# Dense feed-forward stage of layer 0: earlier placement of the layer-1 modulation accumulation on the vector engine, and per-k-tile start of the first gate matmul

A Trainium2 kernel in raw Bass, reviewed for correctness before it was run.

## The reference

~~~python
import math
import jax
import jax.numpy as jnp
from jax import lax
import numpy as np
D_MODEL = 1024
BATCH = 1
SEQ = 256
DEPTH = 2
GRID_W = 64
CTX_LEN = 256
HEAD_DIM = 64
ROPE_THETA = 10000.0
NORM_EPS = 1e-6
Q_BLOCK = 128
NEG_INF = -1e30
ADA_CHUNKS = 6
NA_HEADS = 8
NA_WIN_H = 8
NA_WIN_W = 16
DIFF_HEADS = 4
DIFF_V_DIM = 2 * HEAD_DIM
GQA_Q_HEADS = 8
GQA_KV_HEADS = 2
GQA_GROUP = GQA_Q_HEADS // GQA_KV_HEADS
MLA_HEADS = 8
MLA_NOPE = 64
MLA_ROPE = 32
MLA_QK = MLA_NOPE + MLA_ROPE
MLA_V = 64
MLA_Q_RANK = 256
MLA_KV_RANK = 128
D_FF = 2816
N_EXPERTS = 8
TOP_K = 2
D_FF_EXPERT = 3584
MOE_BLOCK = 128
N_EVEN = (DEPTH + 1) // 2
N_ODD = DEPTH // 2
EVEN_COLS = (NA_HEADS * HEAD_DIM, NA_HEADS * HEAD_DIM, NA_HEADS * HEAD_DIM,
             DIFF_HEADS * 2 * HEAD_DIM, DIFF_HEADS * 2 * HEAD_DIM, DIFF_HEADS * DIFF_V_DIM)
ODD_COLS = (GQA_Q_HEADS * HEAD_DIM, GQA_KV_HEADS * HEAD_DIM, GQA_KV_HEADS * HEAD_DIM,
            MLA_Q_RANK, MLA_KV_RANK, MLA_ROPE)
EVEN_IN = sum(EVEN_COLS)
ODD_IN = sum(ODD_COLS)
EVEN_SPLITS = tuple(int(s) for s in np.cumsum(EVEN_COLS)[:-1])
ODD_SPLITS = tuple(int(s) for s in np.cumsum(ODD_COLS)[:-1])
EVEN_OUT = NA_HEADS * HEAD_DIM + DIFF_HEADS * DIFF_V_DIM
ODD_OUT = GQA_Q_HEADS * HEAD_DIM + MLA_HEADS * MLA_V
kernel_name = 'hybrid_na_diff_gqa_mla_moe_dit'
def rms_norm(x, g):
    xf = x.astype(jnp.float32)
    y = xf * lax.rsqrt(jnp.mean(xf * xf, axis=-1, keepdims=True) + NORM_EPS)
    return (y * g.astype(jnp.float32)).astype(x.dtype)
def modulate(h, shift, scale):
    return h * (1.0 + scale) + shift
def rope_1d(x, pos):
    half = x.shape[-1] // 2
    freqs = ROPE_THETA ** (-jnp.arange(half, dtype=jnp.float32) / half)
    ang = pos.astype(jnp.float32)[:, None] * freqs[None, :]
    cos = jnp.cos(ang).astype(x.dtype)
    sin = jnp.sin(ang).astype(x.dtype)
    x1, x2 = x[..., :half], x[..., half:]
    return jnp.concatenate([x1 * cos - x2 * sin, x1 * sin + x2 * cos], axis=-1)
def rope_2d(x, rows, cols):
    half = x.shape[-1] // 2
    return jnp.concatenate([rope_1d(x[..., :half], rows), rope_1d(x[..., half:], cols)], axis=-1)
def split_heads(t, n_heads, d):
    B, S, _ = t.shape
    return t.reshape(B, S, n_heads, d).transpose(0, 2, 1, 3)
def merge_heads(o):
    B, S = o.shape[0], o.shape[-2]
    return jnp.moveaxis(o, -2, 1).reshape(B, S, -1)
def over_query_blocks(fn, q):
    *lead, S, d = q.shape
    nb = S // Q_BLOCK
    qb = jnp.moveaxis(q.reshape(*lead, nb, Q_BLOCK, d), -3, 0)
    ob = jnp.moveaxis(lax.map(fn, qb), 0, -3)
    return ob.reshape(*ob.shape[:-3], S, ob.shape[-1])
def softmax_attend(q, k, v, scale):
    s = jnp.einsum('bhgqd,bhkd->bhgqk', q, k).astype(jnp.float32) * scale
    p = jax.nn.softmax(s, axis=-1).astype(v.dtype)
    return jnp.einsum('bhgqk,bhkd->bhgqd', p, v)
def diff_attend(q, k, v, lam, scale):
    s = jnp.einsum('bhmqd,bhmkd->bhmqk', q, k).astype(jnp.float32) * scale
    p = jax.nn.softmax(s, axis=-1)
    pd = (p[:, :, 0] - lam * p[:, :, 1]).astype(v.dtype)
    return jnp.einsum('bhqk,bhkd->bhqd', pd, v)
def neighbourhood_attention(q, k, v, k_ctx, v_ctx, rpb, scale):
    B, H, S, d = q.shape
    rows_n = S // GRID_W
    kh = min(NA_WIN_H, rows_n)
    qg = q.reshape(B, H, rows_n, GRID_W, d)
    kg = k.reshape(B, H, rows_n, GRID_W, d)
    vg = v.reshape(B, H, rows_n, GRID_W, d)
    col = jnp.arange(GRID_W)
    c0 = jnp.clip(col - NA_WIN_W // 2, 0, GRID_W - NA_WIN_W)
    col_in = (col[None, :] >= c0[:, None]) & (col[None, :] < c0[:, None] + NA_WIN_W)
    mask = jnp.broadcast_to(col_in[:, None, :], (GRID_W, kh, GRID_W)).reshape(GRID_W, kh * GRID_W)
    dc = jnp.clip(col[None, :] - col[:, None], -(NA_WIN_W - 1), NA_WIN_W - 1) + NA_WIN_W - 1
    n_lat = kh * GRID_W
    def one_row(r):
        r0 = jnp.clip(r - kh // 2, 0, rows_n - kh)
        kb = lax.dynamic_slice_in_dim(kg, r0, kh, axis=2).reshape(B, H, n_lat, d)
        vb = lax.dynamic_slice_in_dim(vg, r0, kh, axis=2).reshape(B, H, n_lat, d)
        qr = lax.dynamic_index_in_dim(qg, r, axis=2, keepdims=False)
        dr = r0 + jnp.arange(kh) - r + NA_WIN_H - 1
        bias = rpb[:, dr[None, :, None], dc[:, None, :]].reshape(H, GRID_W, n_lat)
        s_lat = jnp.einsum('bhqd,bhkd->bhqk', qr, kb).astype(jnp.float32) * scale + bias.astype(jnp.float32)
        s_lat = jnp.where(mask, s_lat, NEG_INF)
        s_ctx = jnp.einsum('bhqd,bhkd->bhqk', qr, k_ctx).astype(jnp.float32) * scale
        p = jax.nn.softmax(jnp.concatenate([s_lat, s_ctx], axis=-1), axis=-1).astype(v.dtype)
        return (jnp.einsum('bhqk,bhkd->bhqd', p[..., :n_lat], vb)
                + jnp.einsum('bhqk,bhkd->bhqd', p[..., n_lat:], v_ctx))
    o = lax.map(one_row, jnp.arange(rows_n))
    return jnp.moveaxis(o, 0, 2).reshape(B, H, S, d)
def even_project(t, w_in, na_q_g, na_k_g, diff_q_g, diff_k_g):
    B, S, _ = t.shape
    qa, ka, va, qb, kb, vb = jnp.split(t @ w_in, EVEN_SPLITS, axis=-1)
    qa = rms_norm(split_heads(qa, NA_HEADS, HEAD_DIM), na_q_g)
    ka = rms_norm(split_heads(ka, NA_HEADS, HEAD_DIM), na_k_g)
    va = split_heads(va, NA_HEADS, HEAD_DIM)
    qb = rms_norm(qb.reshape(B, S, DIFF_HEADS, 2, HEAD_DIM).transpose(0, 2, 3, 1, 4), diff_q_g)
    kb = rms_norm(kb.reshape(B, S, DIFF_HEADS, 2, HEAD_DIM).transpose(0, 2, 3, 1, 4), diff_k_g)
    vb = split_heads(vb, DIFF_HEADS, DIFF_V_DIM)
    return qa, ka, va, qb, kb, vb
def even_mixer(h, hc, w_in, w_out, na_q_g, na_k_g, na_rpb, diff_q_g, diff_k_g,
               lq1, lk1, lq2, lk2, subln_g, layer_idx, need_ctx):
    S = h.shape[1]
    pos = jnp.arange(S)
    rows, cols = pos // GRID_W, pos % GRID_W
    scale = HEAD_DIM ** -0.5
    lam_init = 0.8 - 0.6 * math.exp(-0.3 * layer_idx)
    lam = (jnp.exp(jnp.sum(lq1.astype(jnp.float32) * lk1.astype(jnp.float32)))
           - jnp.exp(jnp.sum(lq2.astype(jnp.float32) * lk2.astype(jnp.float32))) + lam_init)
    qa, ka, va, qb, kb, vb = even_project(h, w_in, na_q_g, na_k_g, diff_q_g, diff_k_g)
    qca, kca, vca, qcb, kcb, vcb = even_project(hc, w_in, na_q_g, na_k_g, diff_q_g, diff_k_g)
    out_a = neighbourhood_attention(qa, ka, va, kca, vca, na_rpb, scale)
    qb = rope_2d(qb, rows, cols)
    kb = rope_2d(kb, rows, cols)
    kb_all = jnp.concatenate([kb, kcb], axis=3)
    vb_all = jnp.concatenate([vb, vcb], axis=2)
    out_b = over_query_blocks(lambda qi: diff_attend(qi, kb_all, vb_all, lam, scale), qb)
    out_b = rms_norm(out_b, subln_g) * (1.0 - lam_init)
    y = jnp.concatenate([merge_heads(out_a), merge_heads(out_b)], axis=-1) @ w_out
    if not need_ctx:
        return y, None
    oca = softmax_attend(qca[:, :, None], kca, vca, scale)[:, :, 0]
    ocb = rms_norm(diff_attend(qcb, kcb, vcb, lam, scale), subln_g) * (1.0 - lam_init)
    yc = jnp.concatenate([merge_heads(oca), merge_heads(ocb)], axis=-1) @ w_out
    return y, yc
def odd_project(t, w_in, gqa_q_g, gqa_k_g, cq_g, w_uq, ckv_g, w_ukv, mla_q_g, mla_k_g):
    B, S, _ = t.shape
    qc, kc, vc, cq, ckv, kr = jnp.split(t @ w_in, ODD_SPLITS, axis=-1)
    qc = rms_norm(qc.reshape(B, S, GQA_KV_HEADS, GQA_GROUP, HEAD_DIM).transpose(0, 2, 3, 1, 4), gqa_q_g)
    kc = rms_norm(split_heads(kc, GQA_KV_HEADS, HEAD_DIM), gqa_k_g)
    vc = split_heads(vc, GQA_KV_HEADS, HEAD_DIM)
    qd = split_heads(rms_norm(cq, cq_g) @ w_uq, MLA_HEADS, MLA_QK)
    kv = split_heads(rms_norm(ckv, ckv_g) @ w_ukv, MLA_HEADS, MLA_NOPE + MLA_V)
    kr = jnp.broadcast_to(split_heads(kr, 1, MLA_ROPE), (B, MLA_HEADS, S, MLA_ROPE))
    kd = jnp.concatenate([kv[..., :MLA_NOPE], kr], axis=-1)
    vd = kv[..., MLA_NOPE:]
    return qc, kc, vc, rms_norm(qd, mla_q_g), rms_norm(kd, mla_k_g), vd
def odd_mixer(h, hc, w_in, w_out, gqa_q_g, gqa_k_g, cq_g, w_uq, ckv_g, w_ukv, mla_q_g, mla_k_g, need_ctx):
    S = h.shape[1]
    pos = jnp.arange(S)
    rows, cols = pos // GRID_W, pos % GRID_W
    qc, kc, vc, qd, kd, vd = odd_project(h, w_in, gqa_q_g, gqa_k_g, cq_g, w_uq, ckv_g, w_ukv, mla_q_g, mla_k_g)
    qcc, kcc, vcc, qcd, kcd, vcd = odd_project(hc, w_in, gqa_q_g, gqa_k_g, cq_g, w_uq, ckv_g, w_ukv, mla_q_g, mla_k_g)
    scale_c = HEAD_DIM ** -0.5
    qc = rope_2d(qc, rows, cols)
    kc_all = jnp.concatenate([rope_2d(kc, rows, cols), kcc], axis=2)
    vc_all = jnp.concatenate([vc, vcc], axis=2)
    out_c = over_query_blocks(lambda qi: softmax_attend(qi, kc_all, vc_all, scale_c), qc)
    scale_d = MLA_QK ** -0.5
    def rope_mla(t):
        return jnp.concatenate([t[..., :MLA_NOPE], rope_2d(t[..., MLA_NOPE:], rows, cols)], axis=-1)
    qd = rope_mla(qd)[:, :, None]
    kd_all = jnp.concatenate([rope_mla(kd), kcd], axis=2)
    vd_all = jnp.concatenate([vd, vcd], axis=2)
    out_d = over_query_blocks(lambda qi: softmax_attend(qi, kd_all, vd_all, scale_d), qd)
    y = jnp.concatenate([merge_heads(out_c), merge_heads(out_d)], axis=-1) @ w_out
    if not need_ctx:
        return y, None
    occ = softmax_attend(qcc, kcc, vcc, scale_c)
    ocd = softmax_attend(qcd[:, :, None], kcd, vcd, scale_d)
    yc = jnp.concatenate([merge_heads(occ), merge_heads(ocd)], axis=-1) @ w_out
    return y, yc
def swiglu(h, w_gate, w_up, w_down):
    return (jax.nn.silu(h @ w_gate) * (h @ w_up)) @ w_down
def moe_swiglu(h, router, w1, w3, w2):
    B, S, D = h.shape
    t = h.reshape(-1, D)
    N = t.shape[0]
    logits = (t @ router).astype(jnp.float32)
    top_val, top_idx = lax.top_k(logits, TOP_K)
    gates = jax.nn.softmax(top_val, axis=-1)
    flat_e = top_idx.reshape(-1)
    flat_tok = jnp.repeat(jnp.arange(N), TOP_K)
    flat_g = gates.reshape(-1)
    order = jnp.argsort(flat_e)
    e_sorted, tok_sorted, g_sorted = flat_e[order], flat_tok[order], flat_g[order]
    counts = jnp.bincount(flat_e, length=N_EXPERTS)
    padded = ((counts + MOE_BLOCK - 1) // MOE_BLOCK) * MOE_BLOCK
    bounds = jnp.cumsum(padded)
    pad_start = bounds - padded
    start = jnp.cumsum(counts) - counts
    dest = pad_start[e_sorted] + jnp.arange(N * TOP_K) - start[e_sorted]
    cap = (-(-(N * TOP_K) // MOE_BLOCK)) * MOE_BLOCK + N_EXPERTS * MOE_BLOCK
    nb = cap // MOE_BLOCK
    slot_tok = jnp.zeros((cap,), jnp.int32).at[dest].set(tok_sorted.astype(jnp.int32))
    slot_g = jnp.zeros((cap,), jnp.float32).at[dest].set(g_sorted)
    block_e = jnp.minimum(jnp.sum(jnp.arange(nb)[:, None] * MOE_BLOCK >= bounds[None, :], axis=1), N_EXPERTS - 1)
    xb = t[slot_tok].reshape(nb, MOE_BLOCK, D)
    def one_block(args):
        xi, e = args
        return (jax.nn.silu(xi @ w1[e]) * (xi @ w3[e])) @ w2[e]
    yb = lax.map(one_block, (xb, block_e)).reshape(cap, D)
    out = jnp.zeros_like(t).at[slot_tok].add(yb * slot_g[:, None].astype(yb.dtype))
    return out.reshape(B, S, D)
def setup_inputs(seed: int = 0) -> dict:
    key = jax.random.key(seed)
    keys = iter(jax.random.split(key, 48))
    def normal(shape, scale):
        return jax.random.normal(next(keys), shape, dtype=jnp.float32) * scale
    def gain(shape):
        return 1.0 + normal(shape, 0.05)
    D = D_MODEL
    return {
        'x': normal((BATCH, SEQ, D), 1.0),
        'c': normal((BATCH, D), 1.0),
        'ctx': normal((BATCH, CTX_LEN, D), 1.0),
        'c_ctx': normal((D,), 1.0),
        'ada_w': normal((DEPTH, D, ADA_CHUNKS * D), 0.5 * D ** -0.5),
        'ada_b': normal((DEPTH, ADA_CHUNKS * D), 0.02),
        'norm1_g': gain((DEPTH, D)),
        'norm2_g': gain((DEPTH, D)),
        'ev_w_in': normal((N_EVEN, D, EVEN_IN), D ** -0.5),
        'ev_w_out': normal((N_EVEN, EVEN_OUT, D), EVEN_OUT ** -0.5),
        'na_q_g': gain((N_EVEN, HEAD_DIM)),
        'na_k_g': gain((N_EVEN, HEAD_DIM)),
        'na_rpb': normal((N_EVEN, NA_HEADS, 2 * NA_WIN_H - 1, 2 * NA_WIN_W - 1), 0.1),
        'diff_q_g': gain((N_EVEN, HEAD_DIM)),
        'diff_k_g': gain((N_EVEN, HEAD_DIM)),
        'diff_lq1': normal((N_EVEN, HEAD_DIM), 0.1),
        'diff_lk1': normal((N_EVEN, HEAD_DIM), 0.1),
        'diff_lq2': normal((N_EVEN, HEAD_DIM), 0.1),
        'diff_lk2': normal((N_EVEN, HEAD_DIM), 0.1),
        'diff_subln_g': gain((N_EVEN, DIFF_V_DIM)),
        'ffn_w_gate': normal((N_EVEN, D, D_FF), D ** -0.5),
        'ffn_w_up': normal((N_EVEN, D, D_FF), D ** -0.5),
        'ffn_w_down': normal((N_EVEN, D_FF, D), D_FF ** -0.5),
        'od_w_in': normal((N_ODD, D, ODD_IN), D ** -0.5),
        'od_w_out': normal((N_ODD, ODD_OUT, D), ODD_OUT ** -0.5),
        'gqa_q_g': gain((N_ODD, HEAD_DIM)),
        'gqa_k_g': gain((N_ODD, HEAD_DIM)),
        'mla_cq_g': gain((N_ODD, MLA_Q_RANK)),
        'mla_w_uq': normal((N_ODD, MLA_Q_RANK, MLA_HEADS * MLA_QK), MLA_Q_RANK ** -0.5),
        'mla_ckv_g': gain((N_ODD, MLA_KV_RANK)),
        'mla_w_ukv': normal((N_ODD, MLA_KV_RANK, MLA_HEADS * (MLA_NOPE + MLA_V)), MLA_KV_RANK ** -0.5),
        'mla_q_g': gain((N_ODD, MLA_QK)),
        'mla_k_g': gain((N_ODD, MLA_QK)),
        'moe_router': normal((N_ODD, D, N_EXPERTS), D ** -0.5),
        'moe_w1': normal((N_ODD, N_EXPERTS, D, D_FF_EXPERT), D ** -0.5),
        'moe_w3': normal((N_ODD, N_EXPERTS, D, D_FF_EXPERT), D ** -0.5),
        'moe_w2': normal((N_ODD, N_EXPERTS, D_FF_EXPERT, D), D_FF_EXPERT ** -0.5),
    }
def reference(x, c, ctx, c_ctx, ada_w, ada_b, norm1_g, norm2_g,
              ev_w_in, ev_w_out, na_q_g, na_k_g, na_rpb, diff_q_g, diff_k_g,
              diff_lq1, diff_lk1, diff_lq2, diff_lk2, diff_subln_g,
              ffn_w_gate, ffn_w_up, ffn_w_down,
              od_w_in, od_w_out, gqa_q_g, gqa_k_g, mla_cq_g, mla_w_uq, mla_ckv_g, mla_w_ukv,
              mla_q_g, mla_k_g, moe_router, moe_w1, moe_w3, moe_w2):
    xc = ctx
    silu_c = jax.nn.silu(c)
    silu_cc = jax.nn.silu(c_ctx)
    for l in range(DEPTH):
        need_ctx = l < DEPTH - 1
        i = l // 2
        even = l % 2 == 0
        sh1, sc1, g1, sh2, sc2, g2 = jnp.split((silu_c @ ada_w[l] + ada_b[l])[:, None, :], ADA_CHUNKS, axis=-1)
        csh1, csc1, cg1, csh2, csc2, cg2 = jnp.split(silu_cc @ ada_w[l] + ada_b[l], ADA_CHUNKS, axis=-1)
        h = modulate(rms_norm(x, norm1_g[l]), sh1, sc1)
        hc = modulate(rms_norm(xc, norm1_g[l]), csh1, csc1)
        if even:
            y, yc = even_mixer(h, hc, ev_w_in[i], ev_w_out[i], na_q_g[i], na_k_g[i], na_rpb[i],
                               diff_q_g[i], diff_k_g[i], diff_lq1[i], diff_lk1[i], diff_lq2[i], diff_lk2[i],
                               diff_subln_g[i], l, need_ctx)
        else:
            y, yc = odd_mixer(h, hc, od_w_in[i], od_w_out[i], gqa_q_g[i], gqa_k_g[i], mla_cq_g[i], mla_w_uq[i],
                              mla_ckv_g[i], mla_w_ukv[i], mla_q_g[i], mla_k_g[i], need_ctx)
        def channel_mix(t):
            if even:
                return swiglu(t, ffn_w_gate[i], ffn_w_up[i], ffn_w_down[i])
            return moe_swiglu(t, moe_router[i], moe_w1[i], moe_w3[i], moe_w2[i])
        x = x + g1 * y
        x = x + g2 * channel_mix(modulate(rms_norm(x, norm2_g[l]), sh2, sc2))
        if need_ctx:
            xc = xc + cg1 * yc
            xc = xc + cg2 * channel_mix(modulate(rms_norm(xc, norm2_g[l]), csh2, csc2))
    return x
_drawn_inputs = setup_inputs
def setup_inputs(seed=0):
    import zlib
    import numpy as np
    out = dict(_drawn_inputs(seed))
    spreads = {}
    factors = {'norm1_g': 5.393,
     'na_q_g': 8.0,
     'na_k_g': 8.0,
     'na_rpb': 8.0,
     'diff_q_g': 6.394,
     'diff_k_g': 8.0,
     'diff_lq1': 5.249,
     'diff_lk1': 8.0,
     'diff_lq2': 5.367,
     'diff_lk2': 8.0,
     'diff_subln_g': 4.937,
     'gqa_q_g': 8.0,
     'gqa_k_g': 8.0,
     'mla_cq_g': 8.0,
     'mla_ckv_g': 8.0,
     'mla_q_g': 8.0,
     'mla_k_g': 8.0}
    for name, (base, spread) in spreads.items():
        noise = np.random.default_rng([zlib.crc32(name.encode()), seed]).standard_normal(out[name].shape)
        drawn = base * np.exp(spread * noise) if base else spread * noise
        out[name] = jnp.asarray(drawn.astype(out[name].dtype))
    for name, factor in factors.items():
        out[name] = (out[name] * factor).astype(out[name].dtype)
    return out
~~~

## The kernel before

This version passed the check below.

Parts that the change does not touch are left out, as marked.

~~~python
import math
from contextlib import ExitStack
import numpy as np
import concourse.bass as bass
from concourse import mybir
F32 = mybir.dt.float32
F32R = mybir.dt.float32r
I32 = mybir.dt.int32
ALU = mybir.AluOpType
ACT = mybir.ActivationFunctionType
AX = mybir.AxisListType
P = 128
D = 1024
KT = D // P
S_LAT = 256
S_ALL = 512
GRID_W = 64
HD = 64
NA_WIN_W = 16
NA_WIN_H = 8
ROPE_THETA = 10000.0
EPS = 1e-6
NEG = -1e30
D_FF = 2816
FT = D_FF // P
D_FFE = 3584
FTE = D_FFE // P
NE = 8
MLA_QK, MLA_NOPE, MLA_ROPE = 96, 64, 32
RPB_DR = 7
RPB_ROW = (2 * GRID_W - 1) * GRID_W
CAP = 128
ROUNDS = -(-S_LAT // CAP)
LAM_INIT = 0.8 - 0.6 * math.exp(-0.3 * 0)
RING = 4
SLOT = 4096
MRING = 3
UNIT = SLOT // 2
NU = 42
URING = 3
MCH = 21
HALF_T = (12, 10)
NUF = 4 * (FT // 2) + 4 * 8
UF = 2
FU = 1024
QF = 4
VEC = [("na_q_g", 64), ("na_k_g", 64), ("diff_q_g", 64), ("diff_k_g", 64), ("gqa_q_g", 64),
       ("gqa_k_g", 64), ("mla_cq_g", 256), ("mla_ckv_g", 128), ("mla_q_g", 96), ("mla_k_g", 96),
       ("diff_subln_g", 128), ("diff_lq1", 64), ("diff_lk1", 64), ("diff_lq2", 64), ("diff_lk2", 64)]
VEC_AT = {}
# ... lines 51 to 54 left out
VEC_N = _o
CST = [("ident", 128), ("upper", 128), ("iota", CAP), ("rope64", 256), ("rope32", 128),
       ("mask", 64), ("rank", 8)]
CST_AT = {}
# ... lines 59 to 62 left out
CST_N = _o
# ... lines 64 to 74 left out
def shape_constants():
# ... lines 76 to 88 left out
    put("mask", np.tile(np.where(inside, 0.0, NEG), (2, 1)))
    put("rank", np.broadcast_to(NE - np.arange(NE), (P, NE)))
    return c
class Chain:
    def __init__(self, eng, sem, reg=None, per=0):
        self.eng, self.sem, self.reg, self.per, self.n = eng, sem, reg, per, 0
    def after(self, ins):
        ins.then_inc(self.sem, 1)
        self.n += 1
        self.eng.wait_ge(self.sem, self.n if self.reg is None else self.reg * self.per + self.n)
def build_kernel(nc, a, out):
    with ExitStack() as ctx:
        def sb(name, shape, dt=F32):
            return ctx.enter_context(nc.sbuf_tensor(name, shape, dt))
        def sem(name):
            return ctx.enter_context(nc.semaphore(name))
# ... lines 105 to 127 left out
        with ExitStack() as scope:
            bt = scope.enter_context(nc.sbuf_tensor("bt", [P, 8, 6, GRID_W], F32))
        with ExitStack() as scope:
            fsa = scope.enter_context(nc.sbuf_tensor("fsa", [P, 3, FU], F32R))
        etab = sb("etab", [P, 3 * FU])
        with ExitStack() as early:
            ring3 = early.enter_context(nc.sbuf_tensor("ring3", [P, SLOT], F32))
            work = early.enter_context(nc.sbuf_tensor("work", [P, 16384], F32))
            hT = early.enter_context(nc.sbuf_tensor("hT", [P, KT, S_ALL], F32))
            scr = early.enter_context(nc.sbuf_tensor("scr", [P, 11, 512], F32))
        with ExitStack() as dense:
            dense.enter_context(nc.sbuf_tensor("ring3_kept", [P, SLOT], F32))
            hTl = dense.enter_context(nc.sbuf_tensor("hTl", [P, KT, S_ALL], F32R))
            hidh = dense.enter_context(nc.sbuf_tensor("hidh", [P, HALF_T[0], S_ALL], F32R))
            hidl = dense.enter_context(nc.sbuf_tensor("hidl", [P, HALF_T[0], S_ALL], F32R))
            hTh = dense.enter_context(nc.sbuf_tensor("hTh", [P, KT, S_ALL], F32R))
            dense.enter_context(nc.sbuf_tensor("scr_kept", [P, 6, 512], F32))
            fsb = dense.enter_context(nc.sbuf_tensor("fsb", [P, FU], F32R))
# ... lines 146 to 156 left out
        ps = [ctx.enter_context(nc.psum_tensor(f"ps{b}", [P, 512], F32)) for b in range(8)]
# ... lines 158 to 191 left out
        NI = ROUNDS * NE + 1
# ... lines 193 to 225 left out
        PRE = len(order)
# ... lines 227 to 309 left out
        s_out = sem("output_stored")
        def first_unit(nm, j):
            if nm == "F0":
                return 4 * j + (16 if j >= 6 else 0)
# ... lines 314 to 442 left out
        for t in range(4):
            for hh in range(2):
# ... lines 445 to 449 left out
                units["UQ"].append(dict(
                    g=at["U1", 0], lhs=[ckvT[:, t * P:(t + 1) * P]], w=[ukvw[:, hh * 512:(hh + 1) * 512]],
                    width=512, bank=b, last=(t == 3 and hh == 1),
                    copies=[(kd[:, :, 0:MLA_NOPE], pv[:, :, 0:64]),
                            (kd[:, :, MLA_NOPE:], krt[:, t, :].unsqueeze(1).to_broadcast([P, 4, 32])),
# ... lines 455 to 462 left out
        for us in units.values():
            v = na = 0
            for un in us:
                if un.get("assembled"):
                    na += 1
                    un["nth_assembled"] = na
                un["x"] = next(i for i, o in enumerate(us) if o is un)
                if un["groups"]:
                    un["v"] = v
                    v += 1
        NV = {nm: sum(1 for u in us if u["groups"]) for nm, us in units.items()}
        LAGT = 2
        def att_plan(layer):
            items, pvs, groups = [], [], []
            tiles = range(4) if layer == 0 else range(2)
            for t in tiles:
# ... lines 479 to 481 left out
                for half in range(2):
                    gp = dict(t=t, half=half)
                    if layer == 0 and half == 0:
                        for h in range(8):
                            rows = slice(64 * (h % 2), 64 * (h % 2) + 64)
# ... lines 487 to 489 left out
                            pvs.append(dict(items=[len(items) - 1], nk=nk, ob=4 + len(pvs) % 2, dv=64,
                                            v=[V0[:, kt, h * 64:h * 64 + 64] for kt in kts],
                                            dst=O0[:, t, h * 64:h * 64 + 64]))
                    elif layer == 0:
                        for h in range(4):
                            for m in range(2):
# ... lines 496 to 498 left out
                            pvs.append(dict(items=[len(items) - 2, len(items) - 1], nk=nk, ob=4 + len(pvs) % 2,
                                            dv=128, v=[V0[:, kt, 512 + h * 128:512 + h * 128 + 128] for kt in kts],
                                            dst=O0[:, t, 512 + h * 128:512 + h * 128 + 128]))
                    elif half == 0:
                        for h in range(8):
                            rows = slice(64 * (h % 2), 64 * (h % 2) + 64)
# ... lines 505 to 517 left out
                    gp["pv1"] = len(pvs)
                    gp["sub"] = layer == 0 and half == 1
                    gp["otok"] = (O0 if layer == 0 else O1)[:, t, half * 512:(half + 1) * 512]
                    groups.append(gp)
# ... lines 522 to 527 left out
            return dict(items=items, pvs=pvs, groups=groups)
        plans = {"A0": att_plan(0), "A1": att_plan(1)}
        DONE_AT = 5
        def closes(pl, i):
# ... lines 532 to 534 left out
        NSTEP = {nm: len(pl["items"]) + DONE_AT + 2 for nm, pl in plans.items()}
        block = ctx.enter_context(nc.Block())
        @block.sync
        def _(sp):
            def load(g, dst, src, wait=True):
                if g >= RING and wait:
                    sp.wait_ge(*released[g - RING])
                sp.dma_start(dst, src).then_inc(slot_full[slot_of(g)], 16)
# ... lines 543 to 546 left out
            sp.dma_start(xT[:, :, S_LAT:S_ALL], a["ctxT"].rearrange("(k p) n -> p k n", p=P)).then_inc(s_x, 16)
            square = {"A0a": (a["ada_w"][0], 0), "A0b": (a["ada_w"][0], 2048), "A1": (a["ada_w"][1], 0),
                      "W0": (a["ev_w_in"], 0), "O0": (a["ev_w_out"], 0), "W1": (a["od_w_in"], 0),
                      "O1": (a["od_w_out"], 0)}
            for g, (nm, j) in enumerate(order):
                if (nm, j) == ("W1", 2):
                    load(g, rslot(g)[:, 0:KT * 160].rearrange("p (a b) -> p a b", b=160), cols(a["od_w_in"], 1024, 160))
                elif nm in square:
                    w, c0 = square[nm]
                    load(g, slot3(g, 512), cols(w, c0 + 512 * j, 512))
                elif nm == "F0":
                    load(g, slot3(g, 256)[:, 0:KT, :], cols(a["ffn_w_gate"], 256 * j, 256))
                    load(g, slot3(g, 256)[:, KT:2 * KT, :], cols(a["ffn_w_up"], 256 * j, 256), wait=False)
                elif nm == "D0":
                    r0 = (j // 4) * HALF_T[0] * P
                    rows = slice(r0, r0 + HALF_T[j // 4] * P)
# ... lines 563 to 593 left out
        def _(pool):
# ... lines 595 to 604 left out
            def rotate(nm):
                s = proj[nm]
                for un in units[nm]:
                    if not un["groups"]:
                        continue
                    if un.get("assembled"):
                        pool.wait_ge(s["normed"], un["nth_assembled"])
                    else:
                        pool.wait_ge(s["taken"], un["x"] + 1)
                    for gr in un["groups"]:
                        nh, hd = gr["nh"], gr["hd"]
                        gb = gr["gain"].unsqueeze(1).to_broadcast([P, nh, hd])
                        if gr["rope"] is None:
                            for o in gr["outs"]:
                                ch.after(pool.tensor_tensor(o, gr["dst"], gb, ALU.mult))
# ... lines 620 to 646 left out
        def _(act):
# ... lines 648 to 670 left out
            def proj_act(nm):
                s = proj[nm]
                def squares(un):
                    v = un["v"]
                    if un.get("assembled"):
                        act.wait_ge(s["taken"], un["x"] + 1)
                    else:
# ... lines 678 to 703 left out
                for x in range(len(us) + 3):
                    if x < len(us) and us[x]["groups"]:
                        squares(us[x])
                        root(us[x])
                    if x >= 3 and us[x - 3]["groups"]:
                        store(us[x - 3])
            def att_act(nm):
                s, pl = att[nm], plans[nm]
                nst = 0
                for i in range(NSTEP[nm]):
                    if i < len(pl["items"]):
                        it = pl["items"][i]
                        act.wait_ge(s["max"], i + 1)
                        if i >= 4:
                            act.wait_ge(s["turned"], pl["items"][i - 4]["pv"] + 1)
# ... lines 719 to 758 left out
            def unit_high(u):
                g, w = unit_src[u]
                if u % 4 == 0:
                    act.wait_ge(slot_full[slot_of(g)], 16 * loads_upto(g))
                if u >= UF:
                    act.wait_ge(f_used, u - UF + 1)
                act.activation(unit_parts(u)[0], w, ACT.Copy).then_inc(f_hi, 1)
            for u in range(UF):
                unit_high(u)
            root("n01", S_ALL)
            for k in range(KT):
                for c in range(2):
                    tc = slice(c * S_LAT, (c + 1) * S_LAT)
                    act.wait_ge(norm["n01"]["scaled"], 2 * k + c + 1)
                    act.activation(hTh[:, k, tc], hraw[:, k, tc], ACT.Identity, bias=ada[:, 0, 24 + k, c:c + 1])\
                       .then_inc(norm["n01"]["ready"], 1)
            for u in range(UF, NUF + UF + 1):
                if u - UF - 1 in up_at:
                    f = up_at[u - UF - 1]
                    act.wait_ge(mul_rd, 2 + f + 1)
                    act.activation(hidh[:, kept(f), :], hbuf[f % 2], ACT.Copy).then_inc(f_hh, 1)
                if u < NUF:
                    unit_high(u)
                if u - UF in gate_at:
                    f = gate_at[u - UF]
                    act.wait_ge(f_used, u - UF + 1)
                    if f >= 2:
                        act.wait_ge(mul_rd, 2 + f - 1)
# ... lines 787 to 790 left out
            proj_act("UQ")
            att_act("A1")
            root("n11", S_LAT)
            shift("n11", 1, 1, S_LAT)
# ... lines 795 to 803 left out
            def tokens_high(n):
                for hh in range(2):
                    act.wait_ge(m_gat, hh + 1 if n is None else n * 2 + (hh + 1))
                    act.activation(xgr[:, 0, 4 * hh:4 * hh + 4, :], v3(ps[4 + hh][:, :], CAP), ACT.Copy)\
                       .then_inc(m_xh, 1)
# ... lines 809 to 812 left out
            with act.Fori(0, total) as n:
                for h in range(NU):
                    if h == 3:
                        sum_copy(n)
                    j = (h - 6) // 4
                    if h % 4 == 2 and 0 <= j < 7:
                        act.wait_ge(m_pe, n * NU + (4 * j + 4 + URING))
                        act.activation(sg[:, j % 2, :], ps[4 + 2 * (j % 2)][:, :], ACT.Silu).then_inc(m_silu, 1)
                    j = (h - 10) // 4
                    if h % 4 == 2 and 0 <= j < 7:
                        act.wait_ge(m_t, n * 7 + (j + 1))
                        act.activation(hidr[:, 0, QF * j:QF * j + QF, :], v3(ps[2 + j % 2][:, :], CAP), ACT.Copy)\
# ... lines 825 to 835 left out
        def _(dve):
# ... lines 837 to 855 left out
            adabm = adab[:, :, :].rearrange("p l m -> p (l m)")
            def acc_step(g, par, nq, k, q, base):
                if k == 0 and q == 0:
                    dve.wait_ge(slot_full[slot_of(g)], 16 * loads_upto(g))
                w = slot3(g, 512)[:, k, :]
# ... lines 861 to 864 left out
                else:
                    dve.wait_ge(acc_st, base + nq * (k - 1) + q + 1)
                    ins = dve.scalar_tensor_tensor(out=d, in0=w, scalar=col, in1=d, op0=ALU.mult, op1=ALU.add)
                if k < KT - 1:
                    ins.then_inc(acc_st, 1)
                elif q == nq - 1:
                    ins.then_inc(acc_rd, 1)
            def acc_take(n, m, nq):
                dve.wait_ge(sum_rd, n + 1)
                ms = slice(m, m + 4)
                dve.tensor_tensor(adam[:, ms, 0:nq], ps[6 + n % 2][:, 0:8].rearrange("p (m c) -> p m c", c=2)[:, :, 0:nq],
                                  adabm[:, ms].unsqueeze(2).to_broadcast([P, 4, nq]), ALU.add).then_inc(take_rd, 1)
            def mod(l, w, nc_=2):
                ch.after(dve.scalar_tensor_tensor(out=amod[:, l, w, :, 0:nc_], in0=ada[:, l, 24 * w + 8:24 * w + 16, 0:nc_],
# ... lines 879 to 889 left out
            def proj_dve(nm, between=lambda x: None):
                s, us = proj[nm], units[nm]
                def first(x, un):
                    if un["copies"]:
                        if un["groups"] and not un.get("assembled"):
                            dve.wait_ge(s["squared"], un["v"] + 1)
                        else:
                            dve.wait_ge(s["done"], x + 1)
                        for d, sr in un["copies"]:
                            ins = dve.tensor_copy(d, sr)
                        if un.get("assembled") or not un["groups"]:
                            ins.then_inc(s["taken"], 1)
                    if un["groups"]:
# ... lines 903 to 912 left out
                def second(un):
# ... lines 914 to 920 left out
                    for gr in un["groups"]:
# ... lines 922 to 924 left out
                        o += gr["nh"]
                    ins.then_inc(s["normed" if un.get("assembled") else "taken"], 1)
                pend = None
                for x, un in enumerate(us):
                    if pend is not None:
                        second(pend)
                        pend = None
# ... lines 932 to 934 left out
                    between(x)
                if pend is not None:
                    second(pend)
            def att_dve(nm):
                s, pl = att[nm], plans[nm]
                nsub = 0
                for i in range(NSTEP[nm]):
                    if i < len(pl["items"]):
# ... lines 943 to 945 left out
                        dve.wait_ge(s["score"], i + 1)
                        if it["bias"] is not None:
                            b3 = bank[:, 0:S_LAT].rearrange("p (r c) -> p r c", c=GRID_W)
                            ch.after(dve.tensor_tensor(b3, b3, it["bias"], ALU.add))
                        ch.after(dve.reduce_max(mx[:, c:c + 1], bank[:, 0:it["nk"]], AX.X))
                        dve.tensor_scalar(nmx[:, c:c + 1], mx[:, c:c + 1], -it["scale"], None, ALU.mult)\
                           .then_inc(s["max"], 1)
                    if 1 <= i <= len(pl["items"]):
                        q = i - 1
# ... lines 955 to 1013 left out
            dve.wait_ge(ada_rd, 1)
            mod(0, 0)
            norm_dve("n00", 0, 0, S_ALL)
            lam_dve()
            steps = [(c, k, q) for c in range(8) for k in range(KT) for q in range(2)]
            def between(x):
                n = len(units["L0"])
                for c, k, q in steps[len(steps) * x // n:len(steps) * (x + 1) // n]:
                    if k == 0 and q == 0 and c >= 2:
                        acc_take(c - 2, 16 + 4 * (c - 2), 2)
                    acc_step(at["A0b", c], c % 2, 2, k, q, c * 2 * (KT - 1))
                if x == 10:
                    bias_dve()
            proj_dve("L0", between)
            acc_take(6, 40, 2)
            acc_take(7, 44, 2)
            dve.wait_ge(take_rd, 8)
            mod(0, 1)
            att_dve("A0")
            def unit_low(u):
                hi, lo = unit_parts(u)
                dve.wait_ge(f_hi, u + 1)
                dve.tensor_tensor(lo, unit_src[u][1], hi.bitcast(F32), ALU.subtract).then_inc(f_lo, 1)
            for u in range(UF):
                unit_low(u)
            out_dve("O0", 0, 2, "n01")
            dve.wait_ge(norm["n01"]["root"], 1)
            ch.after(dve.reciprocal(rstd, rt))
            for n in range(2 * KT + 2):
                if n < 2 * KT:
                    k, c = n // 2, n % 2
                    tc = slice(c * S_LAT, (c + 1) * S_LAT)
                    dve.scalar_tensor_tensor(out=hraw[:, k, tc], in0=xT[:, k, tc], scalar=amod[:, 0, 1, k, c:c + 1],
                                             in1=rstd[:, tc], op0=ALU.mult, op1=ALU.mult)\
                        .then_inc(norm["n01"]["scaled"], 1)
                if n >= 2:
                    k, c = (n - 2) // 2, n % 2
                    tc = slice(c * S_LAT, (c + 1) * S_LAT)
                    dve.wait_ge(norm["n01"]["ready"], n - 1)
                    dve.scalar_tensor_tensor(out=hTl[:, k, tc], in0=hraw[:, k, tc], scalar=ada[:, 0, 24 + k, c:c + 1],
                                             in1=hTh[:, k, tc].bitcast(F32), op0=ALU.add, op1=ALU.subtract)\
                        .then_inc(n01_low, 1)
            dve.sem_inc(mul_rd, 2)
            chunk_at = {first_unit("F0", c): c for c in range(FT // 2)}
            chunk_at[first_unit("D0", 4)] = FT // 2
            st0 = 8 * 2 * (KT - 1)
            for u in range(UF, NUF + UF + 1):
                if u - UF - 1 in up_at:
                    f = up_at[u - UF - 1]
                    dve.wait_ge(silu_rd, f + 1)
                    dve.wait_ge(f_used, u - UF)
                    if f >= 2:
                        dve.wait_ge(f_hl, f - 1)
                    dve.tensor_tensor(hbuf[f % 2], sq[f % 2], ps[2 * (f % 2) + 1][:, :], ALU.mult).then_inc(mul_rd, 1)
                if u - UF - 1 in down_at:
                    n = down_at[u - UF - 1]
                    d = n % KT
                    dve.wait_ge(f_used, u - UF)
                    for c in range(2):
                        tc = slice(c * S_LAT, (c + 1) * S_LAT)
                        ins = dve.scalar_tensor_tensor(out=xT[:, d, tc], in0=ps[4 + n % 2][:, tc],
                                                       scalar=ada[:, 0, 40 + d, c:c + 1], in1=xT[:, d, tc],
                                                       op0=ALU.mult, op1=ALU.add)
                    ins.then_inc(dn_add, 1)
                    if n >= KT:
                        dve.wait_ge(dn_add, n + 1)
                        x = xT[:, d, :]
                        ch.after(dve.tensor_tensor(sq[1 if d else 0], x, x, ALU.mult))
                        if d:
                            ins = dve.tensor_tensor(sq[0], sq[0], sq[1], ALU.add)
                            if d == KT - 1:
                                ins.then_inc(norm["n10"]["square"], 1)
                            else:
                                ch.after(ins)
                if u < NUF:
                    unit_low(u)
                v = u - UF
                c = chunk_at.get(v - v % 4)
                if c is not None:
                    nq = 2 if c < 4 else 1
                    if v % 4 == 0 and c >= 2:
                        acc_take(8 + c - 2, 48 + 4 * (c - 2), 2 if c - 2 < 4 else 1)
                    for k in (2 * (v % 4), 2 * (v % 4) + 1):
                        for z in range(nq):
                            acc_step(at["A1", c], c % 2, nq, k, z, st0)
                    if v % 4 == 3:
                        st0 += nq * (KT - 1)
                elif v == first_unit("D0", 7):
                    acc_take(18, 88, 1)
            acc_take(19, 92, 1)
            dve.wait_ge(take_rd, 20)
            mod(1, 0)
            mod(1, 1, 1)
            norm_dve("n10", 1, 0, S_ALL)
            proj_dve("L1")
            proj_dve("UQ")
            att_dve("A1")
            out_dve("O1", 1, 1, "n11")
            norm_dve("n11", 1, 1, S_LAT)
            def R(i):
                return ro[:, i, :, :]
            def B(ap):
                return ap.unsqueeze(2).to_broadcast([P, 2, NE])
            col = [ro[:, 16 + i, 0, 0:2] for i in range(8)]
            rank = cv("rank").unsqueeze(1).to_broadcast([P, 2, NE])
            dve.wait_ge(rt_mm, 1)
            ch.after(dve.tensor_copy(R(0), ps[5][:, 0:2 * NE].rearrange("p (t e) -> p t e", e=NE)))
            def best(src, eq, one, m):
                ch.after(dve.tensor_reduce(m, src, AX.X, ALU.max))
                ch.after(dve.tensor_tensor(eq, src, B(m), ALU.is_equal))
                ch.after(dve.tensor_tensor(eq, eq, rank, ALU.mult))
                ch.after(dve.tensor_reduce(col[7], eq, AX.X, ALU.max))
                ch.after(dve.tensor_tensor(one, eq, B(col[7]), ALU.is_equal))
            best(R(0), R(1), R(2), col[0])
            ch.after(dve.scalar_tensor_tensor(out=R(3), in0=R(2), scalar=-3e38, in1=R(0), op0=ALU.mult, op1=ALU.add))
            best(R(3), R(1), R(4), col[1])
            dve.tensor_tensor(R(5), R(2), R(4), ALU.add).then_inc(rt_sel, 1)
            dve.tensor_tensor(ro[:, 7, 0, 0:2], col[1], col[0], ALU.subtract).then_inc(rt_ein, 1)
            dve.wait_ge(rt_ex, 1)
            ch.after(dve.tensor_scalar(col[2], ro[:, 8, 0, 0:2], 1.0, None, ALU.add))
            ch.after(dve.reciprocal(col[3], col[2]))
            ch.after(dve.tensor_tensor(col[4], col[3], ro[:, 8, 0, 0:2], ALU.mult))
            ch.after(dve.tensor_tensor(R(9), R(2), B(col[3]), ALU.mult))
            ch.after(dve.tensor_tensor(R(10), R(4), B(col[4]), ALU.mult))
            ch.after(dve.tensor_tensor(R(11), R(9), R(10), ALU.add))
            dve.wait_ge(rt_pos, 1)
            dve.memset(posr[:, :, NI - 1:NI], 0.0)
            dve.memset(gat[:, :, NI - 1:NI], 0.0)
            dve.memset(chs[:, :, NI - 1:NI], 0.0)
            for r in range(ROUNDS):
                rs = slice(r * NE, (r + 1) * NE)
                dve.tensor_scalar(posr[:, :, rs], ps[4][:, 0:2 * NE].rearrange("p (t e) -> p t e", e=NE),
                                  -float(r * CAP), None, ALU.add)
                dve.tensor_copy(gat[:, :, rs], R(11))
# ... lines 1148 to 1161 left out
            def choose(dst, m, table):
                for t in range(2):
                    pc = pf[:, t * NI:t * NI + 1] if m is None else pf[:, bass.ds(m + t * NI, 1)]
                    tc = table[:, t * NI:t * NI + 1] if m is None else table[:, bass.ds(m + t * NI, 1)]
                    ins = dve.tensor_scalar(dst[:, t, :], cv("iota"), pc, tc, ALU.is_equal, ALU.mult)
                return ins
            def tokens_low(n):
                for hh in range(2):
                    dve.wait_ge(m_xh, hh + 1 if n is None else n * 2 + (hh + 1))
                    dve.tensor_tensor(xgr[:, 1, 4 * hh:4 * hh + 4, :], v3(ps[4 + hh][:, :], CAP),
                                      xgr[:, 0, 4 * hh:4 * hh + 4, :].bitcast(F32), ALU.subtract).then_inc(m_xl, 1)
# ... lines 1173 to 1186 left out
            with dve.Fori(0, total) as n:
                for h in range(NU):
# ... lines 1189 to 1192 left out
                    j = (h - 6) // 4
                    if h % 4 == 2 and 0 <= j < 7:
                        dve.wait_ge(m_silu, n * 7 + (j + 1))
                        dve.tensor_tensor(hidtok[:, j % 2, :], sg[:, j % 2, :], ps[5 + 2 * (j % 2)][:, :], ALU.mult)\
                           .then_inc(m_mul, 1)
                    j = (h - 10) // 4
                    if h % 4 == 2 and 0 <= j < 7:
                        dve.wait_ge(m_hh, n * 7 + (j + 1))
                        hs = slice(QF * j, QF * j + QF)
# ... lines 1202 to 1219 left out
        def _(pe):
# ... lines 1221 to 1226 left out
            def ada_first():
# ... lines 1228 to 1233 left out
                for j in range(4):
                    arrived(at["A0a", j])
                    if j >= 2:
                        pe.wait_ge(ada_row, j - 1)
                    w = slot3(at["A0a", j], 512)
                    for k in range(KT):
                        ins = pe.matmul(ps[j % 2][0:2, :], scond[:, 2 * k:2 * k + 2], w[:, k, :],
# ... lines 1241 to 1246 left out
                turn(3)
            def ada_sum(n, par, nq, i=None):
                pe.wait_ge(acc_rd, n + 1 if i is None else i * 2 + (n + 1))
                for m in range(4):
                    for q in range(nq):
                        c = 2 * m + q
                        ins = pe.matmul(ps[6 + n % 2][:, c:c + 1], acc[:, 2 * par + q, m * P:(m + 1) * P], ones[:, 0:1],
                                        start=True, stop=True)
                ins.then_inc(sum_rd, 1)
            def proj_pe(nm, between=lambda x: None):
# ... lines 1257 to 1266 left out
                for x in range(len(us) + LAGT):
                    if x < len(us):
# ... lines 1269 to 1278 left out
                        ins.then_inc(s["done"], 1)
                    if x >= LAGT and us[x - LAGT]["groups"]:
                        turn(us[x - LAGT])
                    between(x)
# ... lines 1283 to 1325 left out
            def out_pe(nm, an, nt):
                s = outp[nm]
                pe.wait_ge(att[an]["ostored"], len(plans[an]["groups"]))
                for d in range(KT):
                    g = at[nm, d // 4]
                    if d % 4 == 0:
                        arrived(g)
                    if d >= 4:
                        pe.wait_ge(s["added"], d - 3)
                    w = slot3(g, 512)
                    for k in range(KT):
                        ins = pe.matmul(ps[d % 4][:, 0:nt], w[:, k, (d % 4) * P:(d % 4 + 1) * P], hT[:, k, 0:nt],
                                        start=(k == 0), stop=(k == KT - 1))
                    ins.then_inc(s["done"], 1)
            pe.wait_ge(s_ones, 1)
            for k in range(KT):
                pe.wait_ge(norm["n00"]["square"], k + 1)
                pe.matmul(ps[6][:, :], ones[:, :], sq[k % 4], start=(k == 0), stop=(k == KT - 1))\
                  .then_inc(norm["n00"]["summed"], 1)
            pe.wait_ge(s_scond, 1)
            ada_first()
            def between(x):
                for c in range(8):
                    if x == min(3 * c + 4, len(units["L0"])):
                        ada_sum(c, c % 2, 2)
            proj_pe("L0", between)
            pe.wait_ge(take_rd, 8)
            pe.wait_ge(proj["L0"]["stored"], NV["L0"])
            pe.wait_ge(proj["L0"]["taken"], len(units["L0"]))
            att_pe("A0", "L0")
            out_pe("O0", "A0", S_ALL)
            norm_pe("n01", S_ALL, sq[0])
            def split3(bank, wh, wl, xh, xl, first, last):
                pe.matmul(bank, wh, xh, start=first, stop=False)
                pe.matmul(bank, wl, xh, start=False, stop=False)
                return pe.matmul(bank, wh, xl, start=False, stop=last)
            def gate_up(c, nq, i=None):
                for q in range(2):
                    f = 2 * c + q
                    pe.wait_ge(mul_rd, f + 1 if i is None else i * 4 + (f + 1))
                    for z in range(2):
                        u = first_unit("F0", c) + 2 * q + z
                        pe.wait_ge(f_lo, u + 1 if i is None else i * 8 + (u + 1))
                        wh, wl = unit_parts(u)
                        for k in range(KT):
                            ins = split3(ps[2 * q + z][:, :], wh[:, k, :], wl[:, k, :], hTh[:, k, :], hTl[:, k, :],
                                         k == 0, k == KT - 1)
                        ins.then_inc(f_used, 1)
                ada_sum(8 + c, c % 2, nq, i)
            def down(half):
                f0, nf = half * HALF_T[0], HALF_T[half]
                for j in range(4 * half, 4 * half + 4):
                    for q in range(2):
                        n = 2 * j + q
                        if n >= 2:
                            pe.wait_ge(dn_add, n - 1)
                        for z in range(2):
                            u = first_unit("D0", j) + 2 * q + z
                            pe.wait_ge(f_lo, u + 1)
                            pe.wait_ge(f_hl, f0 + (z + 1) * nf // 2)
                            wh, wl = unit_parts(u)
                            for k in range(nf // 2):
                                fk = z * nf // 2 + k
                                ins = split3(ps[4 + n % 2][:, :], wh[:, k, :], wl[:, k, :], hidh[:, fk, :],
                                             hidl[:, fk, :], fk == 0, fk == nf - 1)
                            ins.then_inc(f_used, 1)
            pe.wait_ge(n01_low, 2 * KT)
            with pe.Fori(0, 2) as i:
                for j in range(2):
                    gate_up(j, 2, i)
            for c in (4, 5):
                gate_up(c, 1)
            down(0)
            with pe.Fori(0, 2) as i:
                for j in range(2):
                    gate_up(6 + j, 1, i)
            gate_up(10, 1)
            down(1)
            ada_sum(19, 1, 1)
            norm_pe("n10", S_ALL, sq[0])
            proj_pe("L1")
            pe.wait_ge(proj["L1"]["stored"], NV["L1"])
            pe.wait_ge(proj["L1"]["taken"], len(units["L1"]))
            proj_pe("UQ")
            pe.wait_ge(proj["UQ"]["stored"], NV["UQ"])
            pe.wait_ge(proj["UQ"]["taken"], len(units["UQ"]))
            att_pe("A1", "UQ")
            out_pe("O1", "A1", S_LAT)
            norm_pe("n11", S_LAT, sq[0])
            pe.wait_ge(norm["n11"]["ready"], KT)
            for t in range(2):
                for k in range(KT):
                    pe.matmul(ps[5][:, t * NE:(t + 1) * NE], hT[:, k, t * P:(t + 1) * P], rtr[:, k, :],
                              start=(k == 0), stop=(k == KT - 1)) if not (t == 1 and k == KT - 1) else \
                        pe.matmul(ps[5][:, t * NE:(t + 1) * NE], hT[:, k, t * P:(t + 1) * P], rtr[:, k, :],
                                  start=False, stop=True).then_inc(rt_mm, 1)
            for t in range(2):
                for hh in range(2):
                    for q in range(4):
                        ins = pe.transpose(ps[2 * t + hh][:, q * P:(q + 1) * P],
                                           hT[:, 4 * hh + q, t * P:(t + 1) * P], ident)
                    ins.then_inc(tok_t, 1)
            pe.wait_ge(rt_sel, 1)
            up = cv("upper")
            ch0, ch1 = ro[:, 5, 0, :], ro[:, 5, 1, :]
            pe.matmul(ps[4][:, 0:NE], up, ch0, start=True, stop=True)
            pe.matmul(ps[4][:, NE:2 * NE], ones[:, :], ch0, start=True, stop=False)
            pe.matmul(ps[4][:, NE:2 * NE], up, ch1, start=False, stop=True)
            pe.matmul(ps[4][:, 2 * NE:3 * NE], ones[:, :], ch0, start=True, stop=False)
            pe.matmul(ps[4][:, 2 * NE:3 * NE], ones[:, :], ch1, start=False, stop=True).then_inc(rt_pos, 1)
            pe.wait_ge(tok_rd, 4)
            pe.wait_ge(items_rd, 1)
            total = pe.value_load(nit[0:1, 0:1], min_val=NE, max_val=NE * ROUNDS)
            pe.sem_inc(m_pe, URING)
            def gather(n):
                pe.wait_ge(m_sel, 1 if n is None else n + 1)
                for hh in range(2):
                    for q in range(4):
# ... lines 1444 to 1459 left out
            with pe.Fori(0, total) as n:
                for h in range(NU):
# ... lines 1462 to 1466 left out
                    if c < 14:
                        j, part = c // 2, c % 2
                        if part == 0 and half == 0 and j != 1:
                            pe.wait_ge(m_mul, n * 7 + (2 if j == 0 else j + 1))
                        bank = ps[4 + 2 * (j % 2) + part]
# ... lines 1472 to 1501 left out
                    j = (h - 6) // 4
                    if h % 4 == 2 and 0 <= j < 7:
                        pe.wait_ge(m_mul, n * 7 + (j + 3))
                        if j < 2:
# ... lines 1506 to 1516 left out
def kernel(**inputs):
# ... lines 1518 to 1526 left out
    rpb = np.tile(rpb, (1, 1, GRID_W))
# ... lines 1528 to 1541 left out
    for n, v in arrays.items():
        v = np.ascontiguousarray(v)
        feed[f"in_{n}"] = v
        aps[n] = nc.dram_tensor(f"in_{n}", v.shape, F32, kind="ExternalInput").ap()
    o = nc.dram_tensor("out_T", (D, S_LAT), F32, kind="ExternalOutput").ap()
# ... lines 1547 to 1550 left out
~~~

## The change

The layer-1 adaptive-modulation products, which the vector engine interleaves with splitting the dense weights, move one weight unit earlier, with the first share issued before the unit loop starts. The interleaving is put into a helper that computes its semaphore base from the chunk number instead of carrying a running count. On the tensor engine, one wait for the whole normalised activation becomes a wait per k-tile inside the first gate unit, so that its matmuls can begin on the tiles that are ready.

~~~diff
--- before.py
+++ after.py
@@ -1055,9 +1055,23 @@
                         .then_inc(n01_low, 1)
             dve.sem_inc(mul_rd, 2)
             chunk_at = {first_unit("F0", c): c for c in range(FT // 2)}
             chunk_at[first_unit("D0", 4)] = FT // 2
-            st0 = 8 * 2 * (KT - 1)
+            def modulate(v):
+                c = chunk_at.get(v - v % 4)
+                if v == first_unit("D0", 7):
+                    acc_take(18, 88, 1)
+                if c is None:
+                    return
+                nq = 2 if c < 4 else 1
+                if v % 4 == 0 and c >= 2:
+                    acc_take(8 + c - 2, 48 + 4 * (c - 2), 2 if c - 2 < 4 else 1)
+                base = (KT - 1) * (8 * 2 + 2 * min(c, 4) + max(c - 4, 0))
+                for k in (2 * (v % 4), 2 * (v % 4) + 1):
+                    for z in range(nq):
+                        acc_step(at["A1", c], c % 2, nq, k, z, base)
+            for v in range(UF - 1):
+                modulate(v)
             for u in range(UF, NUF + UF + 1):
                 if u - UF - 1 in up_at:
                     f = up_at[u - UF - 1]
                     dve.wait_ge(silu_rd, f + 1)
@@ -1086,21 +1100,9 @@
                             else:
                                 ch.after(ins)
                 if u < NUF:
                     unit_low(u)
-                v = u - UF
-                c = chunk_at.get(v - v % 4)
-                if c is not None:
-                    nq = 2 if c < 4 else 1
-                    if v % 4 == 0 and c >= 2:
-                        acc_take(8 + c - 2, 48 + 4 * (c - 2), 2 if c - 2 < 4 else 1)
-                    for k in (2 * (v % 4), 2 * (v % 4) + 1):
-                        for z in range(nq):
-                            acc_step(at["A1", c], c % 2, nq, k, z, st0)
-                    if v % 4 == 3:
-                        st0 += nq * (KT - 1)
-                elif v == first_unit("D0", 7):
-                    acc_take(18, 88, 1)
+                modulate(u - 1)
             acc_take(19, 92, 1)
             dve.wait_ge(take_rd, 20)
             mod(1, 0)
             mod(1, 1, 1)
@@ -1367,8 +1369,10 @@
                         u = first_unit("F0", c) + 2 * q + z
                         pe.wait_ge(f_lo, u + 1 if i is None else i * 8 + (u + 1))
                         wh, wl = unit_parts(u)
                         for k in range(KT):
+                            if u == 0:
+                                pe.wait_ge(n01_low, 2 * k + 2)
                             ins = split3(ps[2 * q + z][:, :], wh[:, k, :], wl[:, k, :], hTh[:, k, :], hTl[:, k, :],
                                          k == 0, k == KT - 1)
                         ins.then_inc(f_used, 1)
                 ada_sum(8 + c, c % 2, nq, i)
@@ -1388,9 +1392,8 @@
                                 fk = z * nf // 2 + k
                                 ins = split3(ps[4 + n % 2][:, :], wh[:, k, :], wl[:, k, :], hidh[:, fk, :],
                                              hidl[:, fk, :], fk == 0, fk == nf - 1)
                             ins.then_inc(f_used, 1)
-            pe.wait_ge(n01_low, 2 * KT)
             with pe.Fori(0, 2) as i:
                 for j in range(2):
                     gate_up(j, 2, i)
             for c in (4, 5):
~~~

## The check

The check is the build for the chip, then a run in the instruction-level simulator with its race detector on. The run must end, and the outputs must be finite and agree with the reference within bounds. The ways it can end:

A. it passes
B. a data race: two accesses to the same memory (SBUF, PSUM or DRAM) that nothing orders, a PSUM bank conflict among them
C. a semaphore race: a wait that different increments can meet, or an increment or clear that is not ordered with a wait and can change what the wait sees
D. deadlock or hang: instructions wait on each other for ever, whether the build finds the cycle, the simulator stops, or the run times out
E. NaN or inf turns up in an output or on the way
F. wrong values: finite, but they differ from the reference by more than the check allows
G. a read of memory that was never written or still holds another tile's data, or an access out of bounds
H. the build refuses the kernel: no space, an operand or instruction that the hardware rules do not allow, or a check of the builder such as low-precision accumulation
I. the chip stops the program with an error

## The review, before the run

**hTh and hTl against the first gate matmul.** ScalarE writes `hTh[:, k, tc]`. VectorE waits on `norm["n01"]["ready"]`, writes `hTl[:, k, tc]` and increments `n01_low`, in the order k, then c.
- Both halves of tile k are in place when the count reaches 2k+2, which is what `pe.wait_ge(n01_low, 2 * k + 2)` asks. `hTh` is covered transitively, because each `hTl` write waited for its `ready`.
- Unit 0 ends with a wait for 16, so every later unit, including unit 1 on `ps[1]`, is ordered as before.
- The test `u == 0` is a build-time test inside `pe.Fori(0, 2)`. Trip 1 (really unit 8) repeats waits that are already met. Nothing shown clears `n01_low`.
- `pe.wait_ge(mul_rd, ...)` still comes first and needs `dve.sem_inc(mul_rd, 2)`, which VectorE reaches after issuing the whole n01 loop. The overlap gained is therefore small. That increment is not a completion signal, but the k waits cover the writes still in flight.

**Banks ps[0..3].** Their earlier readers are the `out_dve("O0")` additions. These precede the `hTl` writes on VectorE, and the first matmul still waits for `n01_low` of 2.

**Coverage of `modulate(v)`.** The prologue calls v=0, and the loop calls `modulate(u - 1)` for u=2..78, so v runs 1..77.
- Each v occurs once. Chunks start at units 0, 4, ..., 20, then 40, ..., 56, and 60.
- v=72 triggers `acc_take(18, 88, 1)` once, and 72 is not a chunk start. v=76 and 77 do nothing.

**acc_st base.** The old running value started at 112 and grew by 14 for chunks 0–3 and by 7 afterwards. The new formula gives 112, 126, 140, 154, 168, 175, ..., and 7·(16+8+7)=217 for c=11. These are identical.

**acc buffers.**
- Chunks 0 and 1 overwrite what `ada_sum(6)` and `ada_sum(7)` read. `acc_take(6, ...)` and `acc_take(7, ...)` waited for `sum_rd` of 7 and 8 long before.
- Chunk c≥2 starts with `acc_take(8 + c - 2, ...)`, which waits for the matmul that read the same parity.

**ps[6] and ps[7].** `ada_sum(n)` needs `acc_rd` of n+1, which comes from steps after `acc_take(n-2)` read that bank. The read of sum 18 now falls at u=73, well before the n10 square finishes at u=78.

**Cycles between VectorE and TensorE.** `acc_take` for chunk c now runs one unit sooner.
- c=2 runs at u=9 and needs `gate_up(0)` finished: `f_lo` of 4, `mul_rd` of 2 and `acc_rd` of 9. Chunk 0 completes at u=4.
- In general, `gate_up(c-2)` within the first run needs lows up to unit 4c−5 and the product of f=2c−6 at most under `mul_rd >= f+1`. VectorE is past both at u=4c+1.
- Chunks 6 and 7 look back across `down(0)` and have more slack. Chunk 11 at u=61 needs `ada_sum(17)`, whose units 52–55 are long split.
- `unit_low(4)` precedes the end of chunk 0 and needs `f_used` of 3. TensorE reaches that before `ada_sum(8)`, so there is no cycle.

**Weight ring, the least trusted place.** `modulate(0)` now waits for A1 chunk 0 with `f_lo` at 2 instead of 3 and without an earlier `f_used` of 1.
- `order` and `released` are left out. A dense slot holds four units, so its natural release is a multiple of four.
- For later chunks, which start at a unit v that is a multiple of four, the difference between `f_lo` v+2 and v+3 crosses no such boundary. Earlier A1 chunks are already accumulated.
- For chunk 0, a dependence on F0 slot 0 being released would need four lows and would have hung the old version too. Slots of O0 and earlier are finished by then.

**Other points.** The operations, dtypes, shapes and per-accumulator order are unchanged, so the numerics do not move. The helper's local `c`, `k` and `base` leak nowhere. The added waits are ordinary sequencer instructions.

Chances: A 0.92, B 0.02, C 0.01, D 0.03, E 0.003, F 0.01, G 0.003, H 0.003, I 0.001.

Forecast: A

## The result

The version passed the check.

## Which parts matter

Each of these was run through the same check:

- the change without its part at lines 1371 to 1371 (from `ins = split3(ps[2 * q + z][:, :], wh[:, k, :], wl[:, k, :], hTh[:, k, `) of the kernel before: failed with a data race ("RaceCondition: Single-core race (core 0) / READ(hTl) without proper synchronization with prior op WRITE(hTl) which is DVE instruction #607, but this READ is only synchronized with DVE instructions through #606. / Prior Instruction I-3512 : DVE TensorScalarPtr wait:S[n01_ready]>=14 out=[dt.float32r@hTl_set+3328:[[4096, 128], [1, 256]]] in=[dt.float32@work_set+7424:[[16384, 128], [1, 256]], dt.float32@ada_set+61:[[192, 128], [1, 1]], dt.float32@hTh_set+3328:[[4096, 128], [1, 256]]] op0=AluOpType.add reverse0=False op1=AluOpType.subtract reverse1=False appl")
- the change without its part at lines 1392 to 1392 (from `pe.wait_ge(n01_low, 2 * KT)`) of the kernel before: passed the check

## Why

**Reads of `hTl` in the first gate unit.** This is the place that the runs isolate.
- With the `n01_low` waits gone altogether, the check fails with a race on `hTl`. The flagged write has `S[n01_ready]>=14`, an output offset of 3328 = 6·512 + 256, and `ada_set+61`, which is index (24+6)·2 + 1. It is the second half of tile k=6, issued at n=15 of the n01 loop.
- The omitted line asks `pe.wait_ge(n01_low, 2 * k + 2)`, which is 14 at k=6. That same write brings `n01_low` to 14.
- TensorE still had `mul_rd` in front of it, raised by `dve.sem_inc(mul_rd, 2)` after the loop. That increment hangs on no `hTl` write.
- VectorE's last wait before it is for `ready` of 16, and ScalarE gives that after `scaled` reaches 16. The 16th scaled write is issued at n=15, just before the flagged low write.
- The message's "only synchronized with DVE instructions through #606", directly before #607, fits this. The chain covers the scaled write but not the last three low writes: (6,1), (7,0) and (7,1).

**Removal of the blanket wait.** Keeping `pe.wait_ge(n01_low, 2 * KT)` beside the per-tile waits also passes. Either form orders the reads, provided one of them is there. Unit 0 ends with a wait for 16, so units 1 onward are covered too.

A bound of `2 * k + 1` would not itself cover the second half of a tile, although the matmul reads `hTl[:, k, :]` whole. By the chain above, `mul_rd` would still order that half for tiles 0 to 5, and it would be unordered for tiles 6 and 7 (not run).

**`u == 0` in the hardware loop.** `gate_up` is traced once for c=0 inside `pe.Fori(0, 2)`, so trip 1 repeats waits up to 16. The code shown raises `n01_low` only 16 times and never clears it, so these are already met.

**Base of `acc_st`.** The running `st0` gave 112, then +14 for chunks 0 to 3 and +7 after. The closed form `(KT - 1) * (8 * 2 + 2 * min(c, 4) + max(c - 4, 0))` gives the same numbers, ending at 217 for c=11. Too high a base could wait for ever, and too low a base would let an accumulation step read its predecessor early (neither run).

**Shift by one unit.** `NUF` is 76, so u runs 2 to 78. `modulate(u - 1)` covers 1 to 77 and the prologue covers 0, so no share is skipped or doubled.
- At u=4c+1, `acc_take(8 + c - 2, ...)` needs `gate_up(c-2)` in the first run of chunks. That needs lows through unit 4c−5 and, from c=3 on, the product of f=2c−5, which VectorE issued at u=4c−6. There is no cycle.
- The same take orders reuse of `acc` and of `ps[6]` and `ps[7]`.

**Not settled.** No run leaves out the VectorE part alone, so its safety rests on the whole passing and on the counts above. `order` and `released` are left out of the listing, so the earlier wait for chunk 0's weights is closed by the pass, not by lines. No time gain is shown.

## On a chip

No chip run is shown. The new waits rest on `.then_inc(n01_low, 1)` being attached to the instruction that writes `hTl`. The Trainium skill's page "PSUM — Partial Sum Buffer" says that such an update fires on completion and that one on a sequencer-only instruction does not. Whether the tail of the n01 loop really overlaps the first matmuls, and by how much, is open.

## The review in hindsight

The forecast was right. The deciding step was the remark about `dve.sem_inc(mul_rd, 2)`: "That increment is not a completion signal, but the k waits cover the writes still in flight." The run without those waits fails exactly there, on one of the last low writes.

The review also matched count to write correctly, with 2k+2 for both halves of tile k. It judged the gain in overlap to be small, which agrees with the reported race falling on the tail; no timing was measured.

There is one real slip. In the cycle check it names "the product of f=2c−6 at most". For f=2c−3, `mul_rd >= f+1` means 2c−2 in total. Two of these come from the `sem_inc`, so 2c−4 products are needed, the last of them f=2c−5. VectorE issues it at u=4c−6, still before u=4c+1, so the conclusion stands.

The weight ring, named as least trusted, was closed by comparison with the old version rather than by the omitted lines. The pass agrees with it.

## What to carry to other kernels

When one wait for a whole buffer is split into waits per tile, match each count to the write that produces it, and check that the last piece brings the full count before any later reader. Another semaphore that the consumer already waits on may cover most writes but not the last few, if its increment is not attached to the writing instruction; here the run without the tile waits raced on tile 6 of 8. When a running counter becomes a closed form, tabulate both over every chunk, including where the step size changes.
